# A change to a kernel

A Trainium2 kernel in Tile for eight cores. Each change is traced through the code before it is run; then its result is given, and at the end why.

## The reference

~~~python
import jax, jax.numpy as jnp
from jax import lax
import numpy as np
D_MODEL = 1024
BATCH = 1
SEQ = 1024
DEPTH = 1
DEC_BATCH = 1
DEC_SEQ = 2048
PAST_LEN = 128
GRID_W = 64
N_MEM = 256
HEAD_DIM = 64
N_HEADS = 8
N_KV_HEADS = 2
ATTN_W = N_HEADS * HEAD_DIM
KV_W = N_KV_HEADS * HEAD_DIM
POOL_W = 256
POOL_WINDOWS = (2, 4, 8, 16)
POOL_GROUP = POOL_W // len(POOL_WINDOWS)
N_XHEADS = 4
XATTN_W = N_XHEADS * HEAD_DIM
MIX_W = POOL_W + ATTN_W + XATTN_W
IN_W = 2 * POOL_W + 2 * ATTN_W + 2 * KV_W + 2 * XATTN_W
Q_BLOCK = 128
ROPE_THETA = 10000.0
ROPE_PAIRS = HEAD_DIM // 4
EPS = 1e-6
kernel_name = "hybrid_pool_gqa_memory_encoder"
def rms_norm(x, g):
    xf = x.astype(jnp.float32)
    y = xf * lax.rsqrt(jnp.mean(xf * xf, axis=-1, keepdims=True) + EPS)
    return (y * g.astype(jnp.float32)).astype(x.dtype)
def axial_rope(T):
    rows = T // GRID_W
    row = jnp.repeat(jnp.arange(rows), GRID_W).astype(jnp.float32)
    col = jnp.tile(jnp.arange(GRID_W), rows).astype(jnp.float32)
    freqs = ROPE_THETA ** (-jnp.arange(ROPE_PAIRS, dtype=jnp.float32) / ROPE_PAIRS)
    ang = jnp.stack([row[:, None] * freqs, col[:, None] * freqs], axis=1)
    return jnp.cos(ang), jnp.sin(ang)
def apply_rope(x, cos, sin):
    B, T, H, D = x.shape
    xr = x.astype(jnp.float32).reshape(B, T, H, 2, 2, ROPE_PAIRS)
    a, b = xr[..., 0, :], xr[..., 1, :]
    c, s = cos[None, :, None], sin[None, :, None]
    out = jnp.stack([a * c - b * s, b * c + a * s], axis=-2)
    return out.reshape(B, T, H, D).astype(x.dtype)
def multiscale_pool(u, pool_w, pool_scale):
    B, T, _ = u.shape
    uf = u.astype(jnp.float32)
    cs = jnp.concatenate([jnp.zeros((B, 1, POOL_W), jnp.float32), jnp.cumsum(uf, axis=1)], axis=1)
    t = jnp.arange(T)
    outs = []
    for g, w in enumerate(POOL_WINDOWS):
        lo = jnp.clip(t - w // 2, 0, T)
        hi = jnp.clip(t + w - w // 2, 0, T)
        sl = slice(g * POOL_GROUP, (g + 1) * POOL_GROUP)
        csg = cs[:, :, sl]
        cnt = (hi - lo).astype(jnp.float32)[None, :, None]
        mean = (jnp.take(csg, hi, axis=1) - jnp.take(csg, lo, axis=1)) / cnt
        d = (mean - uf[:, :, sl]).astype(u.dtype)
        outs.append(jnp.einsum('btc,cd->btd', d, pool_w[g]))
    return jnp.concatenate(outs, axis=-1) * pool_scale
def block_self_attention(q, k, v):
    B, T, H, D = q.shape
    G = H // N_KV_HEADS
    nb = T // Q_BLOCK
    qb = q.reshape(B, nb, Q_BLOCK, N_KV_HEADS, G, D).transpose(1, 0, 2, 3, 4, 5)
    scale = D ** -0.5
    def one_block(qblk):
        s = jnp.einsum('bqkgd,bskd->bkgqs', qblk, k, preferred_element_type=jnp.float32) * scale
        p = jax.nn.softmax(s, axis=-1)
        return jnp.einsum('bkgqs,bskd->bqkgd', p.astype(v.dtype), v)
    o = lax.map(one_block, qb)
    return o.transpose(1, 0, 2, 3, 4, 5).reshape(B, T, H * D)
def memory_attention(q, k, v):
    B, T, XH, D = q.shape
    s = jnp.einsum('bthd,bmhd->bhtm', q, k, preferred_element_type=jnp.float32) * (D ** -0.5)
    p = jax.nn.softmax(s, axis=-1)
    return jnp.einsum('bhtm,bmhd->bthd', p.astype(v.dtype), v).reshape(B, T, XH * D)
SPLITS = [int(i) for i in np.cumsum([POOL_W, POOL_W, ATTN_W, KV_W, KV_W, ATTN_W, XATTN_W])]
def hybrid_layer(x, mem, cos, sin, norm_pre, norm_post, w_in, pool_w, pool_scale,
                 q_norm, k_norm, mem_norm, w_mem_kv, w_out):
    B, T, _ = x.shape
    h = rms_norm(x, norm_pre)
    z = jnp.einsum('btd,de->bte', h, w_in)
    u_pool, g_pool, q, k, v, g_attn, q_x, g_x = jnp.split(z, SPLITS, axis=-1)
    pool_out = multiscale_pool(u_pool, pool_w, pool_scale) * jax.nn.silu(g_pool)
    q = apply_rope(rms_norm(q.reshape(B, T, N_HEADS, HEAD_DIM), q_norm), cos, sin)
    k = apply_rope(rms_norm(k.reshape(B, T, N_KV_HEADS, HEAD_DIM), k_norm), cos, sin)
    v = v.reshape(B, T, N_KV_HEADS, HEAD_DIM)
    attn_out = block_self_attention(q, k, v) * jax.nn.silu(g_attn)
    mh = rms_norm(mem, mem_norm)
    kv_m = jnp.einsum('bmd,de->bme', mh, w_mem_kv)
    k_m, v_m = jnp.split(kv_m, [XATTN_W], axis=-1)
    M = mem.shape[1]
    x_out = memory_attention(q_x.reshape(B, T, N_XHEADS, HEAD_DIM),
                             k_m.reshape(B, M, N_XHEADS, HEAD_DIM),
                             v_m.reshape(B, M, N_XHEADS, HEAD_DIM)) * jax.nn.silu(g_x)
    mix = jnp.concatenate([pool_out, attn_out, x_out], axis=-1)
    y = jnp.einsum('bte,ed->btd', mix, w_out)
    return x + rms_norm(y, norm_post)
def run_trunk(x, mem, norm_pre, norm_post, w_in, pool_w, pool_scale,
              q_norm, k_norm, mem_norm, w_mem_kv, w_out):
    cos, sin = axial_rope(x.shape[1])
    for l in range(DEPTH):
        x = hybrid_layer(x, mem, cos, sin, norm_pre[l], norm_post[l], w_in[l], pool_w[l], pool_scale[l],
                         q_norm[l], k_norm[l], mem_norm[l], w_mem_kv[l], w_out[l])
    return x
def setup_float32(seed: int = 0) -> dict:
    key = jax.random.key(0)
    ks = jax.random.split(key, 16)
    f32 = jnp.float32
    def gain(k, shape):
        return 1.0 + 0.02 * jax.random.normal(k, shape, f32)
    return {
        "x_prompt": jax.random.normal(ks[0], (BATCH, SEQ, D_MODEL), f32),
        "x_sample": jax.random.normal(ks[1], (DEC_BATCH, DEC_SEQ, D_MODEL), f32),
        "mem_prompt": jax.random.normal(ks[2], (BATCH, N_MEM, D_MODEL), f32),
        "mem_sample": jax.random.normal(ks[3], (DEC_BATCH, N_MEM, D_MODEL), f32),
        "norm_pre": gain(ks[4], (DEPTH, D_MODEL)),
        "norm_post": gain(ks[5], (DEPTH, D_MODEL)),
        "w_in": jax.random.normal(ks[6], (DEPTH, D_MODEL, IN_W), f32) * D_MODEL ** -0.5,
        "pool_w": jax.random.normal(ks[7], (DEPTH, len(POOL_WINDOWS), POOL_GROUP, POOL_GROUP), f32) * POOL_GROUP ** -0.5,
        "pool_scale": 1.0 + 0.1 * jax.random.normal(ks[8], (DEPTH, POOL_W), f32),
        "q_norm": gain(ks[9], (DEPTH, HEAD_DIM)),
        "k_norm": gain(ks[10], (DEPTH, HEAD_DIM)),
        "mem_norm": gain(ks[11], (DEPTH, D_MODEL)),
        "w_mem_kv": jax.random.normal(ks[12], (DEPTH, D_MODEL, 2 * XATTN_W), f32) * D_MODEL ** -0.5,
        "w_out": jax.random.normal(ks[13], (DEPTH, MIX_W, D_MODEL), f32) * MIX_W ** -0.5,
    }
def reference_float32(x_prompt, x_sample, mem_prompt, mem_sample, norm_pre, norm_post, w_in, pool_w, pool_scale,
              q_norm, k_norm, mem_norm, w_mem_kv, w_out):
    y_prompt = run_trunk(x_prompt, mem_prompt, norm_pre, norm_post, w_in, pool_w, pool_scale,
                         q_norm, k_norm, mem_norm, w_mem_kv, w_out)
    y_sample = run_trunk(x_sample, mem_sample, norm_pre, norm_post, w_in, pool_w, pool_scale,
                         q_norm, k_norm, mem_norm, w_mem_kv, w_out)
    return (y_prompt, y_sample)
_drawn_inputs = setup_float32
def setup_float32(seed=0):
    import zlib
    import numpy as np
    out = dict(_drawn_inputs(seed))
    spreads = {}
    factors = {'norm_pre': 2.757, 'norm_post': 3.824, 'q_norm': 8.0, 'k_norm': 8.0, 'mem_norm': 8.0}
    for name, (base, spread) in spreads.items():
        noise = np.random.default_rng([zlib.crc32(name.encode()), seed]).standard_normal(out[name].shape)
        drawn = base * np.exp(spread * noise) if base else spread * noise
        out[name] = __import__('jax').numpy.asarray(drawn.astype(out[name].dtype))
    for name, factor in factors.items():
        out[name] = (out[name] * factor).astype(out[name].dtype)
    return out
def setup_inputs():
    return {k: jnp.asarray(v).astype(jnp.bfloat16) for k, v in setup_float32(0).items()}
def reference(**inputs):
    out = reference_float32(**{k: v.astype(jnp.float32) for k, v in inputs.items()})
    return jax.tree.map(lambda v: v.astype(jnp.bfloat16), out)
~~~

## The kernel

This version passes the check below.

~~~python
import numpy as np
import concourse.bass as bass
from concourse import mybir
from concourse.libnrt import get_dma_mask_from_physical, logical_to_physical_core_id, physical_to_logical_core_id
F32 = mybir.dt.float32
F16 = mybir.dt.float16
BF16 = mybir.dt.bfloat16
AF = mybir.ActivationFunctionType
OP = mybir.AluOpType
AX = mybir.AxisListType
GROUPS = [list(range(8))]
EPS = 1e-6
def input_shard_spec():
    ax = ("core_a", "core_b", "hbm")
    return {
        "mem_prompt": (None, ax, None),
        "mem_sample": (None, ax, None),
    }
def rope_tables():
    freqs = 10000.0 ** (-np.arange(16, dtype=np.float64) / 16)
    tab = np.zeros((8, 128, 3, 2, 64), np.float32)
    p = np.arange(128)
    for c in range(8):
        for j, t in enumerate((256 * c + p, 256 * c + 128 + p, 128 * c + p)):
            row = (t // 64)[:, None] * freqs
            col = (t % 64)[:, None] * freqs
            tab[c, :, j, 0] = np.concatenate([np.cos(row), np.cos(row), np.cos(col), np.cos(col)], 1)
            tab[c, :, j, 1] = np.concatenate([-np.sin(row), np.sin(row), -np.sin(col), np.sin(col)], 1)
    return tab.reshape(8, 128, 384)
def edge_tables():
    tab = np.ones((8, 128, 2, 5, 8), np.float32)
    for c in range(8):
        for half in range(2):
            for hi in range(2):
                w = (2, 4, 8, 16)[2 * half + hi]
                for e, (T, t0) in enumerate(((2048, 256 * c), (2048, 256 * c + 248), (1024, 128 * c), (1024, 128 * c + 120))):
                    t = t0 + np.arange(8)
                    cnt = np.clip(t + w // 2, 0, T) - np.clip(t - w // 2, 0, T)
                    tab[c, hi * 64:hi * 64 + 64, half, e] = w / cnt
                tab[c, hi * 64:hi * 64 + 64, half, 4] = 1.0 / w
    return tab.reshape(8, 128, 80)
def halo_masks():
    m = np.ones((8, 96, 1), np.float32)
    m[0, 64:72] = 0
    m[0, 80:88] = 0
    m[7, 72:80] = 0
    m[7, 88:96] = 0
    return m
U0, GP0, Q0, K0, GA0, QX0, GX0 = 0, 256, 512, 1024, 1280, 1792, 2048
TC = (8, 136, 280)
KP, VP, KM, VMEM = 0, 256, 388, 516
NT = 416
def mates(arm):
    node, phys = divmod(arm, 128)
    logical = physical_to_logical_core_id(phys, node)
    return [node * 128 + logical_to_physical_core_id(logical - logical % 8 + r, node, trn_type="TRN2") for r in range(8)]
def routes(arm):
    m = mates(arm)
    assert all(k // 8 == arm // 8 for k in m)
    return m.index(arm), m[0] % 128, get_dma_mask_from_physical(arm % 128, m[0] % 128)
def kernel(tc, ins, outs):
    nc = tc.nc
    xp, xs = ins["x_prompt"], ins["x_sample"]
    rope_d = nc.inline_tensor(rope_tables(), name="rope_tab")
    edge_d = nc.inline_tensor(edge_tables(), name="edge_tab")
    mask_d = nc.inline_tensor(halo_masks(), name="halo_mask")
    ident_d = nc.inline_tensor(np.eye(128, dtype=np.float16), name="ident_tab")
    from contextlib import ExitStack
    from itertools import chain
    es = ExitStack()
    with es:
        st = es.enter_context(tc.sbuf_pool(name="st", bufs=1))
        wk = es.enter_context(tc.sbuf_pool(name="wk", bufs=2))
        wk1 = es.enter_context(tc.sbuf_pool(name="wk1", bufs=1))
        pp = es.enter_context(tc.sbuf_pool(name="pp", bufs=6))
        wpool = tc.sbuf_pool(name="wpool", bufs=1)
        wp = wpool.__enter__()
        psA = es.enter_context(tc.psum_pool(name="psA", bufs=2))
        psB = es.enter_context(tc.psum_pool(name="psB", bufs=2))
        psC = es.enter_context(tc.psum_pool(name="psC", bufs=2))
        psD = es.enter_context(tc.psum_pool(name="psD", bufs=2))
        x_t = [st.tile([128, 1024], BF16, name=f"x{j}") for j in range(3)]
        x3 = st.tile([96, 1024], BF16, name="x3")
        ident = st.tile([128, 128], F16, name="ident")
        g18 = st.tile([18, 128], BF16, name="g18")
        nrm_qk = st.tile([128, 2, 64], BF16, name="nrm_qk")
        nc.scalar.dma_start(out=ident[:], in_=ident_d[:, :])
        nc.scalar.dma_start(out=g18[0:8, :], in_=ins["norm_pre"][0].rearrange("(a p) -> a p", p=128))
        nc.scalar.dma_start(out=g18[8:16, :], in_=ins["mem_norm"][0].rearrange("(a p) -> a p", p=128))
        nc.scalar.dma_start(out=g18[16:18, :], in_=ins["pool_scale"][0].rearrange("(a p) -> a p", p=128))
        nc.scalar.dma_start(out=nrm_qk[:, 1, :], in_=ins["k_norm"][0:1, :].broadcast_to([128, 64]))
        nc.scalar.dma_start(out=nrm_qk[:, 0, :], in_=ins["q_norm"][0:1, :].broadcast_to([128, 64]))
        pid = nc.sync.partition_id()
        nc.sync.dma_start(out=x_t[0][:], in_=xs[0, bass.ds(pid * 256, 128), :])
        nc.sync.dma_start(out=x_t[1][:], in_=xs[0, bass.ds(pid * 256 + 128, 128), :])
        w_in = wp.tile([128, 8, 2304], BF16, name="w_in")
        w_in_d = ins["w_in"][0].rearrange("(kt p) n -> p kt n", p=128)
        def load_w(c0, n):
            return nc.sync.dma_start(out=w_in[:, :, c0:c0 + n], in_=w_in_d[:, :, c0:c0 + n])
        load_w(K0, 256)
        rope = st.tile([128, 3, 2, 64], F32, name="rope")
        nc.sync.dma_start(out=rope[:].rearrange("p a b c -> p (a b c)"), in_=rope_d[bass.ds(pid, 1), :, :].rearrange("a p f -> (a p) f"))
        load_w(Q0, 512)
        nc.sync.dma_start(out=x_t[2][:], in_=xp[0, bass.ds(pid * 128, 128), :])
        nc.sync.dma_start(out=x3[0:32, :], in_=ins["mem_prompt"][0])
        nc.sync.dma_start(out=x3[32:64, :], in_=ins["mem_sample"][0])
        nc.sync.dma_start(out=x3[64:72, :], in_=xp[0, bass.ds((pid * 128 + 1016) % 1024, 8), :])
        nc.sync.dma_start(out=x3[72:80, :], in_=xp[0, bass.ds((pid * 128 + 128) % 1024, 8), :])
        nc.sync.dma_start(out=x3[80:88, :], in_=xs[0, bass.ds((pid * 256 + 2040) % 2048, 8), :])
        nc.sync.dma_start(out=x3[88:96, :], in_=xs[0, bass.ds((pid * 256 + 256) % 2048, 8), :])
        mask = st.tile([96, 1], F32, name="mask")
        nc.sync.dma_start(out=mask[:], in_=mask_d[bass.ds(pid, 1), :, :].rearrange("a p f -> (a p) f"))
        w_mem = wp.tile([128, 8, 512], BF16, name="w_mem")
        nc.sync.dma_start(out=w_mem[:], in_=ins["w_mem_kv"][0].rearrange("(kt p) n -> p kt n", p=128))
        load_w(GA0, 512)
        pw = st.tile([128, 2, 128], BF16, name="pw")
        edge = st.tile([128, 2, 5, 8], F32, name="edge")
        w_out = st.tile([128, 8, 1024], BF16, name="w_out")
        gpost = st.tile([128, 1024], BF16, name="gpost")
        def behind(send, *dmas):
            for dma in dmas:
                tc.add_manual_dep(dma.ins, send.ins.name, mybir.DependencyInfo(mybir.DependencyClass.Sync, mybir.DependencyReason.DATA), reason="send first")
        def loads2(send):
            behind(send, load_w(QX0, 512), load_w(U0, 512))
        def loads3(send):
            pwd = ins["pool_w"][0].rearrange("(f b) c d -> b c f d", b=2)
            behind(
                send,
                nc.sync.dma_start(out=edge[:].rearrange("p a b c -> p (a b c)"), in_=edge_d[bass.ds(pid, 1), :, :].rearrange("a p f -> (a p) f")),
                *[nc.sync.dma_start(out=pw[b * 64:b * 64 + 64, :, b * 64:b * 64 + 64], in_=pwd[b]) for b in range(2)],
                nc.sync.dma_start(out=w_out[:], in_=ins["w_out"][0].rearrange("(kt p) n -> p kt n", p=128)),
                nc.sync.dma_start(out=gpost[:], in_=ins["norm_post"][0:1, :].broadcast_to([128, 1024])),
            )
        nhalf = st.tile([128, 16], F32, name="nhalf")
        nc.gpsimd.memset(nhalf[:], -0.5)
        warm = st.tile([128, 1], F32, name="warm")
        nc.gpsimd.memset(warm[:], 1.0)
        nc.gpsimd.tensor_tensor(warm[:], warm[:], nhalf[:, 0:1], OP.pow)
        nc.vector.memset(pw[:], 0.0)
        zero = st.tile([128, 512], F16, name="zero")
        nc.vector.memset(zero[:], 0.0)
        sS = st.tile([128, 512], F16, name="sS")
        sV = st.tile([128, 264], F16, name="sV")
        sP = st.tile([128, 772], F16, name="sP")
        nc.vector.memset(sS[:], 1.0)
        nc.vector.memset(sP[:, KP:VP], 1.0)
        nc.vector.memset(sP[:, VP:KM], 2.0)
        nc.vector.memset(sP[:, KM:772], 0.0)
        nc.vector.memset(sV[:], 2.0)
        GS = st.tile([128, 8, 512], F16, name="GS")
        GV = st.tile([128, 8, 264], F16, name="GV")
        GP = st.tile([128, 8, 772], F16, name="GP")
        QA = [st.tile([128, 4, 128], F16, name=f"QA{j}") for j in range(3)]
        QB = [st.tile([128, 4, 128], F16, name=f"QB{j}") for j in range(3)]
        for j in range(3):
            nc.vector.memset(QA[j][64:65, :, :], 0.0)
            nc.vector.memset(QB[j][0:64, :, :], 0.0)
        gT = st.tile([128, 18], F32, name="gT")
        ps = psC.tile([128, 512], F32, name="c")
        nc.tensor.matmul(ps[:, 0:18], lhsT=g18[:], rhs=ident[0:18, 0:18], start=True, stop=True)
        nc.vector.tensor_copy(gT[:], ps[:, 0:18])
        psch = st.tile([128, 2], F32, name="psch")
        nc.vector.tensor_scalar(psch[:], gT[:, 16:18], 0.5, None, OP.mult)
        swap = nrm_qk[:].rearrange("p a (x b i) -> p a x b i", x=2, b=2)
        nc.vector.tensor_scalar(nrm_qk[:, 0, :], nrm_qk[:, 0, :], 0.125, None, OP.mult)
        tabs = [st.tile([128, 3, 2, 64], F32, name=f"tab{a}") for a in range(2)]
        for a in (1, 0):
            nc.vector.tensor_mul(tabs[a][:, :, 0, :], rope[:, :, 0, :], nrm_qk[:, a, :].unsqueeze(1).broadcast_to([128, 3, 64]))
            tv = tabs[a][:, :, 1, :].rearrange("p j (x b i) -> p j x b i", x=2, b=2)
            rv = rope[:, :, 1, :].rearrange("p j (x b i) -> p j x b i", x=2, b=2)
            for b in range(2):
                nc.vector.tensor_mul(tv[:, :, :, b, :], rv[:, :, :, b, :], swap[:, a, :, 1 - b, :].unsqueeze(1).broadcast_to([128, 3, 2, 16]))
        hT = st.tile([128, 8, NT], F16, name="hT")
        memT = st.tile([128, 8, 64], F16, name="memT")
        def rstd_of(ssq, n, scale, rows=128, tag="rstd"):
            v = wk.tile([128, 16], F32, name="var_" + tag)
            nc.vector.tensor_scalar(v[:rows, :n], ssq, scale, EPS, OP.mult, OP.add)
            r = wk.tile([128, 16], F32, name=tag)
            nc.gpsimd.tensor_tensor(r[:rows, :n], v[:rows, :n], nhalf[:rows, :n], OP.pow)
            return r
        def prep(j):
            x, rows = (x_t[j], 128) if j < 3 else (x3, 96)
            junk = wk1.tile([128, 1024], BF16, name="junk")
            ssq = wk.tile([128, 1], F32, name="ssq")
            nc.scalar.activation(junk[:rows, :], x[:rows, :], AF.Square, accum_out=ssq[:rows, :])
            yield
            r = rstd_of(ssq[:rows, :], 1, 1.0 / 1024, rows)
            if j == 3:
                nc.vector.tensor_mul(r[:96, 0:1], r[:96, 0:1], mask[:])
            yield
            h = wk.tile([128, 1024], F16, name="h")
            nc.vector.tensor_scalar(h[:rows, :], x[:rows, :], r[:rows, 0:1], None, OP.mult)
            yield
            pt = psC.tile([128, 8, 128], F16, name="c")
            for kt in range(8):
                nc.tensor.transpose(pt[:, kt, 0:rows], h[:rows, kt * 128:kt * 128 + 128], ident[:rows, :rows])
            yield
            if j < 3:
                nc.vector.tensor_mul(hT[:, :, TC[j]:TC[j] + 128], pt[:], gT[:, 0:8].unsqueeze(2).broadcast_to([128, 8, 128]))
            else:
                nc.vector.tensor_mul(memT[:], pt[:, :, 0:64], gT[:, 8:16].unsqueeze(2).broadcast_to([128, 8, 64]))
                for src, dst in ((64, 272), (72, 408), (80, 0), (88, 264)):
                    nc.vector.tensor_mul(hT[:, :, dst:dst + 8], pt[:, :, src:src + 8], gT[:, 0:8].unsqueeze(2).broadcast_to([128, 8, 8]))
            yield
        def idle(n):
            for _ in range(n):
                yield
        def tok_mm(ps, j, c0, n):
            for kt in range(8):
                nc.tensor.matmul(ps, lhsT=hT[:, kt, TC[j]:TC[j] + 128], rhs=w_in[:, kt, c0:c0 + n], start=kt == 0, stop=kt == 7)
        def rope_apply(out, z, j, a, nh, eng):
            sq = wk.tile([128, nh * 64], F32, name="sq_%d" % a)
            nc.scalar.activation(sq[:, :nh * 64], z, AF.Square)
            yield
            ss = wk.tile([128, 16], F32, name=f"ss{a}")
            nc.vector.tensor_reduce(ss[:, :nh], sq[:, :nh * 64].rearrange("p (h d) -> p h d", d=64), AX.X, OP.add)
            r = rstd_of(ss[:, :nh], nh, 1.0 / 64, tag=f"rstd_h{a}")
            yield
            t1 = wk.tile([128, nh * 64], F32, name="t1_%d" % a)
            t2 = wk.tile([128, nh * 64], F32, name="t2_%d" % a)
            zv = z.rearrange("p (h d) -> p h d", d=64)
            z5 = z.rearrange("p (h x b i) -> p h x b i", x=2, b=2, i=16)
            t15 = t1[:, :nh * 64].rearrange("p (h d) -> p h d", d=64)
            t25 = t2[:, :nh * 64].rearrange("p (h x b i) -> p h x b i", x=2, b=2, i=16)
            C = tabs[a][:, j, 0, :].unsqueeze(1).broadcast_to([128, nh, 64])
            S = tabs[a][:, j, 1, :].rearrange("p (x b i) -> p x b i", x=2, b=2)
            nc.vector.tensor_mul(t15, zv, C)
            yield
            for b in range(2):
                nc.vector.tensor_mul(t25[:, :, :, b, :], z5[:, :, :, 1 - b, :],
                                     S[:, :, b, :].unsqueeze(1).broadcast_to([128, nh, 2, 16]))
            yield
            eng.tensor_add(t1[:, :nh * 64], t1[:, :nh * 64], t2[:, :nh * 64])
            eng.tensor_mul(out, t15, r[:, :nh].unsqueeze(2).broadcast_to([128, nh, 64]))
            yield
        def kv(j, pool, tag):
            ps = pool.tile([128, 512], F32, name=tag)
            tok_mm(ps[:, 0:256], j, K0, 256)
            kr = wk.tile([128, 128], F16, name="kr")
            yield
            yield from rope_apply(kr[:].rearrange("p (h d) -> p h d", d=64), ps[:, 0:128], j, 1, 2, nc.vector)
            yield from idle(1)
            if j < 2:
                vdst = sV[:, j * 132:j * 132 + 132]
                ka, kb = sS[0:64, j * 128:j * 128 + 128], sS[64:128, 256 + j * 128:256 + j * 128 + 128]
            else:
                vdst = sP[:, VP:VP + 132]
                ka, kb = sP[0:64, 0:128], sP[64:128, 128:256]
            pt = psC.tile([128, 128], F16, name="c")
            nc.tensor.transpose(pt[:], kr[:], ident[:])
            yield
            nc.vector.tensor_copy(ka, pt[0:64, :])
            nc.scalar.copy(kb, pt[64:128, :])
            nc.scalar.copy(vdst.rearrange("p (h d) -> p h d", d=66)[:, :, 0:64], ps[:, 128:256].rearrange("p (h d) -> p h d", d=64))
            yield
        def memkv():
            ps = psC.tile([128, 512], F32, name="c")
            for f in range(2):
                for kt in range(8):
                    nc.tensor.matmul(ps[:, f * 64:f * 64 + 64], lhsT=w_mem[:, kt, f * 128:f * 128 + 128], rhs=memT[:, kt, :], start=kt == 0, stop=kt == 7)
                yield
            nc.scalar.copy(sP[:, KM:KM + 128], ps[:, 0:128])
            ps2 = psC.tile([128, 512], F32, name="c")
            for kt in range(8):
                nc.tensor.matmul(ps2[0:64, 0:256], lhsT=memT[:, kt, :], rhs=w_mem[:, kt, 256:512], start=kt == 0, stop=kt == 7)
            yield
            nc.scalar.copy(sP[0:64, VMEM:VMEM + 256], ps2[0:64, 0:256])
            yield
        def gather(dst, src, stream):
            with tc.collective(replica_groups=GROUPS, shared_outs=[dst[:]], sems=1, stream=stream) as cc:
                (recv,) = cc.sems
                inc = cc.remote_dma_broadcast_einops(dst[:], src[:], remote_sem=recv, repeat="R p f -> S p R f")
                cc.wait_inc(recv, inc, acquire=[dst[:]])
            return cc.last_trigger
        def qproj(j, pool, tag, eng):
            ps = pool.tile([128, 512], F32, name=tag)
            for kt in range(8):
                nc.tensor.matmul(ps[:], lhsT=hT[:, kt, TC[j]:TC[j] + 128], rhs=w_in[:, kt, Q0:Q0 + 512], start=kt == 0, stop=kt == 7)
                if kt % 2:
                    yield
            qr = wk.tile([128, 4, 2, 64], F16, name="qr")
            yield from rope_apply(qr[:].rearrange("p a b d -> p b a d"), ps[:], j, 0, 8, eng)
            yield from idle(3)
            pt = psC.tile([128, 4, 128], F16, name="c")
            for p in range(4):
                nc.tensor.transpose(pt[:, p, :], qr[:, p, :, :].rearrange("p b d -> p (b d)"), ident[:])
            yield
            nc.scalar.copy(QA[j][0:64, :, :], pt[0:64, :, :])
            nc.vector.tensor_copy(QB[j][64:128, :, :], pt[64:128, :, :])
            yield
        gate = [st.tile([128, 768], F16, name=f"gate{j}") for j in range(3)]
        def silu2(out, z, n):
            t = wk.tile([128, 512], F32, name="tanh")
            nc.scalar.activation(t[:, :n], z, AF.Tanh, scale=0.5)
            yield
            nc.vector.scalar_tensor_tensor(out, t[:, :n], 1.0, z, OP.add, OP.mult)
        def gates(j):
            for c0, n, o in ((GA0, 512, 0), (GX0, 256, 512)):
                ps = psC.tile([128, 512], F32, name="c")
                for kt in range(8):
                    nc.tensor.matmul(ps[:, 0:n], lhsT=hT[:, kt, TC[j]:TC[j] + 128], rhs=w_in[:, kt, c0:c0 + n], start=kt == 0, stop=kt == 7)
                    if kt % 2:
                        yield
                yield from silu2(gate[j][:, o:o + n], ps[:, 0:n], n)
                yield
        QX = st.tile([128, 2, NT], F16, name="QX")
        def feat_mm(ps, c0):
            for kt in range(8):
                nc.tensor.matmul(ps[:, 0:NT], lhsT=w_in[:, kt, c0:c0 + 128], rhs=hT[:, kt, :], start=kt == 0, stop=kt == 7)
                if kt % 2:
                    yield
        def qx():
            for f in range(2):
                ps = psC.tile([128, 512], F32, name="c")
                yield from feat_mm(ps, QX0 + f * 128)
                nc.scalar.mul(QX[:, f, :], ps[:, 0:NT], 0.125)
                yield
        mixP = st.tile([128, 2, NT], F16, name="mixP")
        def pool():
            for f in range(2):
                ps = psC.tile([128, 512], F32, name="c")
                yield from feat_mm(ps, GP0 + f * 128)
                gp = wk.tile([128, NT], F16, name="gp")
                yield from silu2(gp[:], ps[:, 0:NT], NT)
                yield
                ps = psC.tile([128, 512], F32, name="c")
                yield from feat_mm(ps, U0 + f * 128)
                u = wk.tile([128, NT], F32, name="u")
                nc.scalar.copy(u[:], ps[:, 0:NT])
                yield
                s = wk.tile([128, NT], F32, name="s0")
                nc.gpsimd.tensor_add(s[:, 1:NT], u[:, 0:NT - 1], u[:, 1:NT])
                lo, hi = 1, NT
                if f == 0:
                    s2 = wk.tile([128, NT], F32, name="s1")
                    nc.gpsimd.tensor_add(s2[64:128, 2:NT - 1], s[64:128, 1:NT - 2], s[64:128, 3:NT])
                    yield
                    nc.gpsimd.tensor_copy(s[64:128, 2:NT - 1], s2[64:128, 2:NT - 1])
                else:
                    s2 = wk.tile([128, NT], F32, name="s1")
                    nc.gpsimd.tensor_add(s2[:, 2:NT - 1], s[:, 1:NT - 2], s[:, 3:NT])
                    yield
                    s = wk.tile([128, NT], F32, name="s0")
                    nc.gpsimd.tensor_add(s[:, 4:NT - 3], s2[:, 2:NT - 5], s2[:, 6:NT - 1])
                    s2 = wk.tile([128, NT], F32, name="s1")
                    yield
                    nc.gpsimd.tensor_add(s2[64:128, 8:NT - 8], s[64:128, 4:NT - 12], s[64:128, 12:NT - 4])
                    nc.gpsimd.tensor_copy(s[64:128, 8:NT - 8], s2[64:128, 8:NT - 8])
                for e, c in enumerate((8, 256, 280, 400)):
                    nc.gpsimd.tensor_mul(s[:, c:c + 8], s[:, c:c + 8], edge[:, f, e, :])
                yield
                d = wk.tile([128, NT], F16, name="d")
                nc.vector.scalar_tensor_tensor(d[:, 8:408], s[:, 8:408], edge[:, f, 4, 0:1], u[:, 8:408], OP.mult, OP.subtract)
                ps = psC.tile([128, 512], F32, name="c")
                yield from idle(4)
                nc.tensor.matmul(ps[:, 8:408], lhsT=pw[:, f, :], rhs=d[:, 8:408], start=True, stop=True)
                yield
                nc.vector.scalar_tensor_tensor(mixP[:, f, 8:408], ps[:, 8:408], psch[:, f:f + 1], gp[:, 8:408], OP.mult, OP.mult)
                yield
        nk = (16, 16, 8)
        def keys(j, b, kt):
            if j < 2:
                r, i = kt // 2, kt % 2
                k = GS[0:65, r, i * 128:i * 128 + 128] if b == 0 else GS[:, r, 256 + i * 128:256 + i * 128 + 128]
                v = GV[:, r, i * 132 + b * 66:i * 132 + b * 66 + 65]
            else:
                k = GP[0:65, kt, 0:128] if b == 0 else GP[:, kt, 128:256]
                v = GP[:, kt, VP + b * 66:VP + b * 66 + 65]
            return k, v
        def keys4(j, b, c):
            if j < 2:
                return GS[0:65, 2 * c:2 * c + 2, 0:256] if b == 0 else GS[:, 2 * c:2 * c + 2, 256:512]
            return GP[0:65, 4 * c:4 * c + 4, 0:128] if b == 0 else GP[:, 4 * c:4 * c + 4, 128:256]
        def maxes():
            post = []
            for j in range(3):
                nch = nk[j] // 4
                for b in range(2):
                    Q = QA[j][0:65] if b == 0 else QB[j][:]
                    mx = wk.tile([128, 4, 4], F32, name="mx")
                    for h in range(4):
                        for c in range(nch):
                            ps = psA.tile([128, 512], F32, name="a")
                            nc.tensor.matmul(ps[:], lhsT=Q[:, h, :], rhs=keys4(j, b, c), start=True, stop=True)
                            nc.vector.reduce_max(mx[:, h, c:c + 1], ps[:], AX.X)
                            yield
                            if post:
                                next(post[0], None) or post.pop()
                    post.append(max_row(j, b, mx[:, :, 0:nch]))
            for _ in post[0]:
                yield
        def max_row(j, b, mx):
            mneg = wk.tile([128, 4], F16, name="mneg")
            nc.vector.tensor_reduce(mneg[:], mx, AX.X, OP.max, negate=True)
            for _ in range(2):
                yield True
            ps = psA.tile([128, 512], F32, name="a")
            for h in range(4):
                nc.tensor.matmul(ps[0:65, h * 128:h * 128 + 128], lhsT=mneg[:, h:h + 1].broadcast_to([128, 65]), rhs=ident[:], start=True, stop=True)
            if b == 0:
                nc.scalar.copy(QA[j][64:65, :, :].rearrange("p h q -> p (h q)"), ps[64:65, :])
            else:
                nc.scalar.copy(QB[j][0:1, :, :].rearrange("p h q -> p (h q)"), ps[0:1, :])
            yield True
        mixT = [st.tile([128, 6, 128], F16, name=f"mixT{j}") for j in range(3)]
        def attend():
            todo = [(j, b, kt) for j in range(3) for b in range(2) for kt in range(nk[j])]
            ready, ends = [], []
            acc = None
            def scores(j, b, kt):
                Q = QA[j][0:65] if b == 0 else QB[j][:]
                ps = psB.tile([128, 512], F32, name="b")
                nc.tensor.matmul(ps[:], lhsT=keys(j, b, kt)[0], rhs=Q.rearrange("p h q -> p (h q)"), start=True, stop=True)
                P = pp.tile([128, 4, 128], F16, name="P")
                nc.scalar.activation(P[:].rearrange("p h q -> p (h q)"), ps[:], AF.Exp)
                ready.append(P)
            scores(*todo[0])
            scores(*todo[1])
            for i, (j, b, kt) in enumerate(todo):
                if kt == 0:
                    acc = psD.tile([128, 4, 65], F32, name="d")
                    nc.tensor.matmul(acc[:].rearrange("p h d -> p (h d)"), lhsT=zero[:, 0:128], rhs=zero[:, 0:260], start=True, stop=False, skip_group_check=True)
                if i + 2 < len(todo):
                    scores(*todo[i + 2])
                P = ready.pop(0)
                for h in range(4):
                    nc.tensor.matmul(acc[:, h, :], lhsT=P[:, h, :], rhs=keys(j, b, kt)[1], start=False, stop=kt == nk[j] - 1, skip_group_check=True)
                if ends:
                    next(ends[0], None) or ends.pop()
                if kt == nk[j] - 1:
                    ends.append(finish(j, b, acc))
                yield
            for _ in ends[0]:
                yield
        done = set()
        def finish(j, b, acc):
            rs = wk.tile([128, 4], F32, name="rs")
            nc.vector.reciprocal(rs[:], acc[:, :, 64])
            mix = wk.tile([128, 4, 64], F16, name="mix")
            for h in range(4):
                nc.vector.scalar_tensor_tensor(mix[:, h, :], acc[:, h, 0:64], rs[:, h:h + 1], gate[j][:, (b * 4 + h) * 64:(b * 4 + h) * 64 + 64], OP.mult, OP.mult)
            yield True
            pt = psD.tile([128, 2, 128], F16, name="d")
            for i in range(2):
                nc.tensor.transpose(pt[:, i, :], mix[:, 2 * i:2 * i + 2, :].rearrange("p h d -> p (h d)"), ident[:])
            nc.vector.tensor_copy(mixT[j][:, 2 * b:2 * b + 2, :], pt[:])
            done.add((j, b))
            yield True
        VM = st.tile([128, 2, 2, 256], F16, name="VM")
        def mem_values():
            for q in range(4):
                for s in range(2):
                    src = GP[32 * s:32 * s + 32, :, VMEM:VMEM + 256].rearrange("p (t q) f -> p t q f", q=4)[:, :, q, :]
                    nc.sync.dma_start(out=VM[32 * q:32 * q + 32, s, :, :], in_=src)
        def memattn(j):
            s = 1 if j < 2 else 0
            mneg = wk.tile([128, 4], F32, name="mnegx")
            l = wk.tile([128, 4], F32, name="l")
            P = wk.tile([128, 4, 256], F16, name="Px")
            for h in range(4):
                f, o = h // 2, h % 2 * 64
                ps = psC.tile([128, 512], F32, name="c")
                nc.tensor.matmul(ps[:, 0:256], lhsT=QX[o:o + 64, f, TC[j]:TC[j] + 128],
                                 rhs=GP[o:o + 64, :, KM + f * 64 + s * 32:KM + f * 64 + s * 32 + 32], start=True, stop=True)
                nc.vector.tensor_reduce(mneg[:, h:h + 1], ps[:, 0:256], AX.X, OP.max, negate=True)
                nc.scalar.activation(P[:, h, :], ps[:, 0:256], AF.Exp, bias=mneg[:, h:h + 1], accum_out=l[:, h:h + 1])
                yield
            pt = psC.tile([128, 8, 128], F16, name="c")
            for h in range(4):
                for t in range(2):
                    nc.tensor.transpose(pt[:, 2 * h + t, :], P[:, h, t * 128:t * 128 + 128], ident[:])
            yield
            PT = wk.tile([128, 8, 128], F16, name="PT")
            nc.vector.tensor_copy(PT[:], pt[:])
            yield
            acc = psC.tile([128, 4, 64], F32, name="c")
            for h in range(4):
                for t in range(2):
                    nc.tensor.matmul(acc[:, h, :], lhsT=PT[:, 2 * h + t, :], rhs=VM[:, s, t, h * 64:h * 64 + 64], start=t == 0, stop=t == 1)
            yield
            rs = wk.tile([128, 4], F32, name="rsx")
            nc.vector.reciprocal(rs[:], l[:])
            nc.vector.tensor_scalar(rs[:], rs[:], 0.5, None, OP.mult)
            yield
            mix = wk.tile([128, 4, 64], F16, name="mixx")
            for h in range(4):
                nc.vector.scalar_tensor_tensor(mix[:, h, :], acc[:, h, :], rs[:, h:h + 1], gate[j][:, 512 + h * 64:512 + h * 64 + 64], OP.mult, OP.mult)
            yield
            pt = psC.tile([128, 2, 128], F16, name="c")
            for i in range(2):
                nc.tensor.transpose(pt[:, i, :], mix[:, 2 * i:2 * i + 2, :].rearrange("p h d -> p (h d)"), ident[:])
            nc.vector.tensor_copy(mixT[j][:, 4:6, :], pt[:])
            yield
        def to_rank0(dst, src, stream):
            engines = [routes(k) for k in range(512)]
            with tc.collective(replica_groups=GROUPS, shared_outs=[dst[:]], sems=1, stream=stream) as cc:
                (recv,) = cc.sems
                for arm in tc.SwitchCoreId([mybir.EngineType.Pool]):
                    rank, home, mask = engines[int(arm)]
                    cc.remote_dma_fused([bass.RemoteDMATransfer(
                        dma_engine_mask=mask, srcs=[src[:]],
                        dsts=[bass.Dst(dst[:, rank, :], rid=arm.pa.rid, pnc=home % 8, write_sem=recv.sem)])])
                    if rank == 0:
                        cc.wait_inc(recv, sum(bin(routes(m)[2]).count("1") for m in mates(int(arm))), acquire=[dst[:]])
        def outproj(j, pool, tag):
            ps = [pool.tile([128, 512], F32, name=tag) for _ in range(2)]
            for i, kt in enumerate((0, 1, 6, 7, 2, 3, 4, 5)):
                lhsT = mixP[:, kt, TC[j]:TC[j] + 128] if kt < 2 else mixT[j][:, kt - 2, :]
                for n in range(2):
                    nc.tensor.matmul(ps[n][:], lhsT=lhsT, rhs=w_out[:, kt, n * 512:n * 512 + 512], start=i == 0, stop=i == 7)
                yield
            ssq = wk.tile([128, 2], F32, name="ssqy")
            junk = wk1.tile([128, 1024], BF16, name="junk")
            for n in range(2):
                nc.scalar.activation(junk[:, 0:512], ps[n][:], AF.Square, accum_out=ssq[:, n:n + 1])
            yield
            nc.vector.tensor_add(ssq[:, 0:1], ssq[:, 0:1], ssq[:, 1:2])
            r = rstd_of(ssq[:, 0:1], 1, 1.0 / 1024, tag="rstd_y")
            yield
            y = wk.tile([128, 1024], F16, name="y")
            ob = wk.tile([128, 1024], BF16, name="ob")
            for n in range(2):
                c = slice(n * 512, n * 512 + 512)
                nc.vector.scalar_tensor_tensor(y[:, c], ps[n][:], r[:, 0:1], gpost[:, c], OP.mult, OP.mult)
                nc.vector.tensor_add(ob[:, c], y[:, c], x_t[j][:, c])
            yield
            to_rank0(R[j], ob, f"o{j}")
            if j < 2:
                dst = outs[1][0].rearrange("(r t p) f -> t p r f", t=2, p=128)[j]
            else:
                dst = outs[0][0].rearrange("(r p) f -> p r f", p=128)
            nc.sync.dma_start(out=dst, in_=R[j][:], cond=pid < 1)
        def run(*gens):
            for g in gens:
                for _ in g:
                    pass
        R = []
        top, att = maxes(), attend()
        q = [qproj(0, psB, "b", nc.vector), qproj(1, psB, "b", nc.gpsimd), qproj(2, psC, "c", nc.gpsimd)]
        g = [gates(j) for j in range(3)]
        def some(gen, n):
            for _ in range(n):
                next(gen)
        fixed = tc.manual_schedule(engines={mybir.EngineType.PE})
        fixed.__enter__()
        kvs = [kv(0, psA, "a"), kv(1, psA, "a"), kv(2, psC, "c")]
        run(prep(0), prep(1))
        some(kvs[0], 1)
        some(kvs[1], 1)
        some(q[0], 4)
        some(q[1], 2)
        run(kvs[0])
        some(q[1], 2)
        run(kvs[1])
        gather(GS, sS, "s")
        loads2(gather(GV, sV, "v"))
        some(g[0], 4)
        run(prep(2), prep(3), q[0])
        def lane1():
            yield from q[1]
            yield from q[2]
            yield from qx()
            yield from memattn(0)
            yield from pool()
        def lane2():
            yield from g[0]
            yield from kvs[2]
            yield from memkv()
            loads3(gather(GP, sP, "p"))
            mem_values()
            for j in (1, 2):
                yield from g[j]
        def lane3():
            wpool.__exit__(None, None, None)
            rp = es.enter_context(tc.sbuf_pool(name="rp", bufs=1, reuse_waits="tile"))
            R.extend(rp.tile([128, 8, 1024], BF16, name=f"R{j}") for j in range(3))
            while (0, 1) not in done:
                yield
            yield from outproj(0, psC, "c")
            yield from memattn(1)
            yield from memattn(2)
            while (1, 1) not in done:
                yield
            yield from outproj(1, psA, "a")
        def lanes():
            a, b = lane1(), lane2()
            live = [a, b]
            while live:
                for g in list(live):
                    try:
                        next(g)
                        yield
                    except StopIteration:
                        live.remove(g)
            yield from lane3()
        work, due = lanes(), 0.0
        for i in range(80 + 22):
            next(top, None)
            if i == 12:
                fixed.__exit__(None, None, None)
            if i >= 22:
                next(att, None)
            due += 1.25 if i < 22 else 2
            while due >= 1:
                due -= 1
                next(work, None)
        run(top, work)
        tail = outproj(2, psC, "c")
        some(tail, 6)
        run(att, tail)
~~~

## The check

Each version is built for the chip and then run in the instruction-level simulator with its race detector on. The run must end, and the outputs must be finite and agree with the reference within bounds. A version can fail by a data race, a semaphore race, a deadlock, NaN or inf, wrong values, a read of memory that it has not written, or a refusal by the build. The simulator fills memory that was never written with NaN and refuses most reads of bytes that still belong to an earlier tile. Tile gives a tile its slot at its first write; tiles of one tag take their slots in the order in which the code first writes them, while other ready work may be reordered; a deadlock over slots is found when the kernel is built.

## Change 1, to the kernel above

~~~diff
--- before.py
+++ after.py
@@ -101,6 +101,7 @@
         rope = st.tile([128, 3, 2, 64], F32, name="rope")
         nc.sync.dma_start(out=rope[:].rearrange("p a b c -> p (a b c)"), in_=rope_d[bass.ds(pid, 1), :, :].rearrange("a p f -> (a p) f"))
         load_w(Q0, 512)
+        load_w(GA0, 512)
         nc.sync.dma_start(out=x_t[2][:], in_=xp[0, bass.ds(pid * 128, 128), :])
         nc.sync.dma_start(out=x3[0:32, :], in_=ins["mem_prompt"][0])
         nc.sync.dma_start(out=x3[32:64, :], in_=ins["mem_sample"][0])
@@ -112,7 +113,6 @@
         nc.sync.dma_start(out=mask[:], in_=mask_d[bass.ds(pid, 1), :, :].rearrange("a p f -> (a p) f"))
         w_mem = wp.tile([128, 8, 512], BF16, name="w_mem")
         nc.sync.dma_start(out=w_mem[:], in_=ins["w_mem_kv"][0].rearrange("(kt p) n -> p kt n", p=128))
-        load_w(GA0, 512)
         pw = st.tile([128, 2, 128], BF16, name="pw")
         edge = st.tile([128, 2, 5, 8], F32, name="edge")
         w_out = st.tile([128, 8, 1024], BF16, name="w_out")
@@ -131,14 +131,14 @@
                 nc.sync.dma_start(out=w_out[:], in_=ins["w_out"][0].rearrange("(kt p) n -> p kt n", p=128)),
                 nc.sync.dma_start(out=gpost[:], in_=ins["norm_post"][0:1, :].broadcast_to([128, 1024])),
             )
+        zero = st.tile([128, 512], F16, name="zero")
+        nc.vector.memset(zero[:], 0.0)
         nhalf = st.tile([128, 16], F32, name="nhalf")
         nc.gpsimd.memset(nhalf[:], -0.5)
         warm = st.tile([128, 1], F32, name="warm")
         nc.gpsimd.memset(warm[:], 1.0)
         nc.gpsimd.tensor_tensor(warm[:], warm[:], nhalf[:, 0:1], OP.pow)
         nc.vector.memset(pw[:], 0.0)
-        zero = st.tile([128, 512], F16, name="zero")
-        nc.vector.memset(zero[:], 0.0)
         sS = st.tile([128, 512], F16, name="sS")
         sV = st.tile([128, 264], F16, name="sV")
         sP = st.tile([128, 772], F16, name="sP")
@@ -162,19 +162,12 @@
         psch = st.tile([128, 2], F32, name="psch")
         nc.vector.tensor_scalar(psch[:], gT[:, 16:18], 0.5, None, OP.mult)
         swap = nrm_qk[:].rearrange("p a (x b i) -> p a x b i", x=2, b=2)
-        nc.vector.tensor_scalar(nrm_qk[:, 0, :], nrm_qk[:, 0, :], 0.125, None, OP.mult)
         tabs = [st.tile([128, 3, 2, 64], F32, name=f"tab{a}") for a in range(2)]
-        for a in (1, 0):
-            nc.vector.tensor_mul(tabs[a][:, :, 0, :], rope[:, :, 0, :], nrm_qk[:, a, :].unsqueeze(1).broadcast_to([128, 3, 64]))
-            tv = tabs[a][:, :, 1, :].rearrange("p j (x b i) -> p j x b i", x=2, b=2)
-            rv = rope[:, :, 1, :].rearrange("p j (x b i) -> p j x b i", x=2, b=2)
-            for b in range(2):
-                nc.vector.tensor_mul(tv[:, :, :, b, :], rv[:, :, :, b, :], swap[:, a, :, 1 - b, :].unsqueeze(1).broadcast_to([128, 3, 2, 16]))
         hT = st.tile([128, 8, NT], F16, name="hT")
         memT = st.tile([128, 8, 64], F16, name="memT")
         def rstd_of(ssq, n, scale, rows=128, tag="rstd"):
             v = wk.tile([128, 16], F32, name="var_" + tag)
-            nc.vector.tensor_scalar(v[:rows, :n], ssq, scale, EPS, OP.mult, OP.add)
+            nc.gpsimd.tensor_scalar(v[:rows, :n], ssq, scale, EPS, OP.mult, OP.add)
             r = wk.tile([128, 16], F32, name=tag)
             nc.gpsimd.tensor_tensor(r[:rows, :n], v[:rows, :n], nhalf[:rows, :n], OP.pow)
             return r
@@ -437,8 +430,8 @@
             rs = wk.tile([128, 4], F32, name="rs")
             nc.vector.reciprocal(rs[:], acc[:, :, 64])
             mix = wk.tile([128, 4, 64], F16, name="mix")
-            for h in range(4):
-                nc.vector.scalar_tensor_tensor(mix[:, h, :], acc[:, h, 0:64], rs[:, h:h + 1], gate[j][:, (b * 4 + h) * 64:(b * 4 + h) * 64 + 64], OP.mult, OP.mult)
+            nc.vector.tensor_mul(mix[:], acc[:, :, 0:64], rs[:].unsqueeze(2).broadcast_to([128, 4, 64]))
+            nc.vector.tensor_mul(mix[:], mix[:], gate[j][:, b * 256:b * 256 + 256].rearrange("p (h d) -> p h d", d=64))
             yield True
             pt = psD.tile([128, 2, 128], F16, name="d")
             for i in range(2):
@@ -483,8 +476,8 @@
             nc.vector.tensor_scalar(rs[:], rs[:], 0.5, None, OP.mult)
             yield
             mix = wk.tile([128, 4, 64], F16, name="mixx")
-            for h in range(4):
-                nc.vector.scalar_tensor_tensor(mix[:, h, :], acc[:, h, :], rs[:, h:h + 1], gate[j][:, 512 + h * 64:512 + h * 64 + 64], OP.mult, OP.mult)
+            nc.vector.tensor_mul(mix[:], acc[:], rs[:].unsqueeze(2).broadcast_to([128, 4, 64]))
+            nc.vector.tensor_mul(mix[:], mix[:], gate[j][:, 512:768].rearrange("p (h d) -> p h d", d=64))
             yield
             pt = psC.tile([128, 2, 128], F16, name="c")
             for i in range(2):
@@ -504,25 +497,33 @@
                         cc.wait_inc(recv, sum(bin(routes(m)[2]).count("1") for m in mates(int(arm))), acquire=[dst[:]])
         def outproj(j, pool, tag):
             ps = [pool.tile([128, 512], F32, name=tag) for _ in range(2)]
-            for i, kt in enumerate((0, 1, 6, 7, 2, 3, 4, 5)):
+            order = (0, 1, 6, 7, 2, 3, 4, 5)
+            def part(i, n):
+                kt = order[i]
                 lhsT = mixP[:, kt, TC[j]:TC[j] + 128] if kt < 2 else mixT[j][:, kt - 2, :]
-                for n in range(2):
-                    nc.tensor.matmul(ps[n][:], lhsT=lhsT, rhs=w_out[:, kt, n * 512:n * 512 + 512], start=i == 0, stop=i == 7)
+                nc.tensor.matmul(ps[n][:], lhsT=lhsT, rhs=w_out[:, kt, n * 512:n * 512 + 512], start=i == 0, stop=i == 7)
+            for i in range(6):
+                part(i, 0)
+                part(i, 1)
                 yield
             ssq = wk.tile([128, 2], F32, name="ssqy")
             junk = wk1.tile([128, 1024], BF16, name="junk")
             for n in range(2):
+                part(6, n)
+                part(7, n)
                 nc.scalar.activation(junk[:, 0:512], ps[n][:], AF.Square, accum_out=ssq[:, n:n + 1])
-            yield
-            nc.vector.tensor_add(ssq[:, 0:1], ssq[:, 0:1], ssq[:, 1:2])
+                yield
+            nc.gpsimd.tensor_add(ssq[:, 0:1], ssq[:, 0:1], ssq[:, 1:2])
             r = rstd_of(ssq[:, 0:1], 1, 1.0 / 1024, tag="rstd_y")
             yield
             y = wk.tile([128, 1024], F16, name="y")
             ob = wk.tile([128, 1024], BF16, name="ob")
-            for n in range(2):
-                c = slice(n * 512, n * 512 + 512)
-                nc.vector.scalar_tensor_tensor(y[:, c], ps[n][:], r[:, 0:1], gpost[:, c], OP.mult, OP.mult)
-                nc.vector.tensor_add(ob[:, c], y[:, c], x_t[j][:, c])
+            lo, hi = slice(0, 512), slice(512, 1024)
+            nc.scalar.mul(y[:, hi], ps[1][:], r[:, 0:1])
+            nc.vector.scalar_tensor_tensor(y[:, lo], ps[0][:], r[:, 0:1], gpost[:, lo], OP.mult, OP.mult)
+            nc.vector.tensor_add(ob[:, lo], y[:, lo], x_t[j][:, lo])
+            nc.vector.tensor_mul(y[:, hi], y[:, hi], gpost[:, hi])
+            nc.vector.tensor_add(ob[:, hi], y[:, hi], x_t[j][:, hi])
             yield
             to_rank0(R[j], ob, f"o{j}")
             if j < 2:
@@ -534,28 +535,38 @@
             for g in gens:
                 for _ in g:
                     pass
+        def some(gen, n):
+            for _ in range(n):
+                next(gen)
         R = []
         top, att = maxes(), attend()
         q = [qproj(0, psB, "b", nc.vector), qproj(1, psB, "b", nc.gpsimd), qproj(2, psC, "c", nc.gpsimd)]
         g = [gates(j) for j in range(3)]
-        def some(gen, n):
-            for _ in range(n):
-                next(gen)
         fixed = tc.manual_schedule(engines={mybir.EngineType.PE})
         fixed.__enter__()
         kvs = [kv(0, psA, "a"), kv(1, psA, "a"), kv(2, psC, "c")]
+        warmup = psC.tile([128, 512], F32, name="c")
+        for _ in range(14):
+            nc.tensor.matmul(warmup[:], lhsT=zero[:, 0:128], rhs=zero[:], start=True, stop=True)
         run(prep(0), prep(1))
+        nc.vector.tensor_scalar(nrm_qk[:, 0, :], nrm_qk[:, 0, :], 0.125, None, OP.mult)
+        for a in (1, 0):
+            nc.vector.tensor_mul(tabs[a][:, :, 0, :], rope[:, :, 0, :], nrm_qk[:, a, :].unsqueeze(1).broadcast_to([128, 3, 64]))
+            tv = tabs[a][:, :, 1, :].rearrange("p j (x b i) -> p j x b i", x=2, b=2)
+            rv = rope[:, :, 1, :].rearrange("p j (x b i) -> p j x b i", x=2, b=2)
+            for b in range(2):
+                nc.vector.tensor_mul(tv[:, :, :, b, :], rv[:, :, :, b, :], swap[:, a, :, 1 - b, :].unsqueeze(1).broadcast_to([128, 3, 2, 16]))
         some(kvs[0], 1)
         some(kvs[1], 1)
         some(q[0], 4)
-        some(q[1], 2)
         run(kvs[0])
         some(q[1], 2)
         run(kvs[1])
         gather(GS, sS, "s")
         loads2(gather(GV, sV, "v"))
+        some(q[1], 2)
         some(g[0], 4)
-        run(prep(2), prep(3), q[0])
+        run(q[0])
         def lane1():
             yield from q[1]
             yield from q[2]
@@ -563,7 +574,9 @@
             yield from memattn(0)
             yield from pool()
         def lane2():
+            yield from prep(2)
             yield from g[0]
+            yield from prep(3)
             yield from kvs[2]
             yield from memkv()
             loads3(gather(GP, sP, "p"))
@@ -594,13 +607,13 @@
                         live.remove(g)
             yield from lane3()
         work, due = lanes(), 0.0
-        for i in range(80 + 22):
+        for i in range(80 + 20):
             next(top, None)
             if i == 12:
                 fixed.__exit__(None, None, None)
-            if i >= 22:
+            if i >= 20:
                 next(att, None)
-            due += 1.25 if i < 22 else 2
+            due += 1.25 if i < 20 else 2
             while due >= 1:
                 due -= 1
                 next(work, None)
~~~

### Trace

1. The diff, in order.
 - `load_w(GA0, 512)` moves earlier on the sync queue. The `zero` memset moves ahead of the other memsets.
 - The `tabs` arithmetic moves from setup to after `run(prep(0), prep(1))`.
 - `rstd_of`'s scale and add go from VectorE to GpSimd (`var_*` tiles).
 - `finish` and `memattn` form `mix` with two multiplies each.
 - `outproj` is split by `part(i, n)`. The `ssq` add goes to GpSimd and the upper half of `y` to `nc.scalar.mul`.
 - `some` moves up. A `warmup` tile (psC, tag `c`) takes 14 matmuls.
 - `q[1]`'s second pair of steps moves after the gathers. `prep(2)` and `prep(3)` move into `lane2`.
 - The driver's constant 22 becomes 20 in three places.

2. Loads and setup. `GA0` covers columns 1280 to 1792 of `w_in`, the same bytes as before. `zero` is written before `warmup` and before `attend`. `tabs` are written before `run(kvs[0])` reaches `tabs[a][:, j, 0, :]`. `some(kvs[0], 1)` stops at the yield after `kr`, and `some(q[0], 4)` stops inside the matmul loop. No table is read early.

3. GpSimd operands. `ssq` and `ss` passed to `rstd_of` are `wk` SBUF tiles, and so is `ssqy`. The Trainium skill's PSUM page bars GpSimd from PSUM, and none of these lies there.

4. Multiplies in `finish`. `tensor_mul(mix, acc, rs)` has one PSUM input and one SBUF input, then `mix * gate` has two SBUF inputs starting at partition 0. `b * 256` equals `(b * 4 + h) * 64` at h = 0. The f16 rounding between them is small. In `memattn`, 512:768 matches the former slices.

5. `outproj`. Each `ps[n]` gets `start` at i = 0 and `stop` at i = 7, and the two tiles are separate banks. In the tail, `some(tail, 6)` covers kt 0, 1, 6, 7, 2, 3. The last two need `mixT[2]` from `finish(2, 0)`. The loop is 100 trips and `att` starts at 20, so it takes 80 steps. `finish(2, 0)` is queued at step 71 and its second part runs at step 73, inside them. kt 4 and 5 are emitted after `run(att)`. The order holds.

6. `warmup` in psC. The first `c` tile is the `gT` one and the second is `warmup`. It has no reader, so it can be released after its last matmul, and `prep(0)`'s `pt` takes the slot freed by `tensor_copy(gT...)`. No cycle arises here.

7. Does moving `prep(2)` and `prep(3)` let a reader go first? Count `lane1` steps. `q[1]` has 10 left (5 rope, 3 idle, transposes, copies), steps 1 to 10. `q[2]` is 11 to 24, `qx` 25 to 34, and `memattn(0)` starts at 35. In `lane2`, `prep(2)` is 1 to 5, the rest of `g[0]` 6 to 13, `prep(3)` 14 to 18, `kvs[2]` 19 to 27, `memkv` 28 to 31, and the GP gather is at 32. `q[2]` reads `hT` at 11 after the write at 5. `qx` reads the halos at 25 after the write at 18. `memattn(0)` reads `GP` at 35 after the gather at 32.

8. Can psC deadlock there? At step 26 `kvs[2]`'s `pt` wants a slot while its own `ps` and `qx`'s `ps` are held. `fixed.__exit__` runs at i = 12, after 15 work steps, so PE order is no longer pinned by step 26. `qx`'s remaining matmuls and `nc.scalar.mul(QX...)` need nothing from `kvs[2]`, and the `vdst` copy out of `kvs[2]`'s `ps` does not need `pt`. A slot comes free.

9. The driver constant: does `attend` still read `QA` and `QB` after the max rows are written? For j = 0, `nch` = 4, so each b takes 16 steps of `top`. Chunks of b = 0 run at i = 0 to 15. At i = 16 `post.append(max_row(...))` happens and the first b = 1 chunk is emitted.
 The generator advances at i = 17 (`mneg`), 18 (second yield) and 19 (matmul and copy into `QA[0][64:65]`).
 `attend` first runs at i = 20, after `next(top, None)`. So `scores(*todo[0])` sees row 64. b = 0 closes by one trip.

10. The same for b = 1. Its chunks run at i = 16 to 31. At i = 20 the old generator is exhausted and `ends`-style `post.pop()` empties the list. At i = 32 the b = 1 row is appended; it advances at 33 (`mneg`), 34 (second yield), 35 (copy into `QB[0][0:1]`).
 `attend` runs its loop index n at i = 20 + n and calls `scores(*todo[i + 2])`. `todo[16]` is (0, 1, 0), so it is issued at n = 14, i = 34. `next(top)` at 34 only reaches the second yield.
 So `scores(0, 1, 0)` is emitted one trip before the copy into `QB[0][0:1]`. With 22 it fell at i = 36, after 35.

11. What does that read find? `nc.vector.memset(QB[j][0:64, :, :], 0.0)` filled the rows, so it is written memory and no unwritten read. Tile then orders the later copy behind this read as a write-after-read, so there is no race either. The row holding minus the maximum is zero, and `sS`'s row of ones multiplies zero. The scores for key tile 0 lack the shift.

12. Size of the unshifted scores. `q_norm` and `k_norm` carry factor 8 each, with 0.125 on q. The dot product of 64 terms has a spread near 8 · 8 · 0.125 · 8 = 64. `P` is F16, whose limit 65504 is about exp(11). Over 128 keys and 512 query columns many scores pass 11, so `AF.Exp` writes inf into `P`.
 In `acc`, column 64 becomes inf. `reciprocal` gives 0, and inf times 0 in `finish` is NaN.

13. A second place. For j = 1, b = 0 the chunks are i = 32 to 47, with append at 48 and copy at 51. `todo[32]` is scored at n = 30, i = 50. It misses `QA[1][64:65]` in the same way, where the memset also left 0. At n = 31, i = 51, the copy comes first, so only single key tiles are spoiled.

14. Weighing. The slot, lane and operand changes all close. The shift from 22 to 20 fixes the program order of a read ahead of its write, so it fails on every schedule. The forecast is inf in `P` for (0, 1, 0), then NaN in the attention heads of b = 1, as the first failure.

Verdict before the run: it produces NaN or inf (chance of passing: 3 in 100).

### Result

The version produced NaN or inf.

~~~text
concourse.bass_interp.WorkerFailure: Worker process crashed during simulation: 1 (exit code 1), 2 (exit code 1), 3 (exit code 1), 4 (exit code 1), 5 (exit code 1), 6 (exit code 1), 7 (exit code 1), 8 (exit code 1)
Worker 1 raised bass_rust.NonfiniteError: dt.float32@b_781_set:[[512, 128], [1, 512]]_acted has 5426 nonfinite elements, 8.2794189453125%
(The other workers' errors are in this exception's `raised`, and on stderr.)
~~~

## Trying a fix

Step 10 found it, and step 13 its twin. All eight workers stop; worker 1 names `b_781`, a `psB` score tile under `Exp`. Its 8.28 percent nonfinite share, 5426 of 65536, fits unshifted scores of spread 64 passing float32's exponent limit of about 88.7, before F16's limit in step 12.

~~~diff
--- before.py
+++ after.py
@@ -386,6 +386,5 @@
             mneg = wk.tile([128, 4], F16, name="mneg")
             nc.vector.tensor_reduce(mneg[:], mx, AX.X, OP.max, negate=True)
-            for _ in range(2):
-                yield True
+            yield True
             ps = psA.tile([128, 512], F32, name="a")
             for h in range(4):
~~~

With one yield fewer, the maximum rows are copied at trips 18, 34, 50, 66, 74 and 81. Their first scores are issued at 20, 34, 50, 66, 82 and 90, and `next(top)` precedes `next(att)` within a trip, so all six copies come first. The start at 20 stays. Each row's `psA` tile moves one chunk earlier but waits only for `mneg`, so a slot cycle is unlikely; a value fault hidden behind the NaN is the remaining risk. Chance of passing: 93 in 100.

The patched version passed the check.

The run confirms that the patch cures the fault in the simulator (the patched version was not run on a chip): all six rows are emitted before their first scores, and `attend` still starts at 20. It gives up one chunk of `maxes` between `mneg` and the row's matmul. For (0, 1), (1, 0) and (1, 1), copy and first scores share a trip, so they rest on `next(top, None)` preceding `next(att, None)`. Restoring 22 would also mend it, at the cost of the earlier start.

## Why change 1 failed

Tile keeps a read that the code emits first ahead of a later write of the same bytes, so program order alone decides whether a score sees its row. With 22, the first scores of (0, 1), (1, 0) and (1, 1) fell at 36, 52 and 68, one trip after their copies at 35, 51 and 67. That one trip was the whole protection, and 20 took two.

On a chip the harm is real, not run: the program itself omits the shift for those key tiles, so their weights disagree with the rest of the softmax even where exp does not overflow.

The trace in hindsight. Step 10 decided it. Recounted, the copies at 19, 35 and 51, the scores at 20, 34 and 50, `finish(2, 0)` at steps 71 to 73 and the lane counts of step 7 all stand. Step 13 stops short: (1, 1, 0) is scored at 66 before its copy at 67, and so misses as well. The same yield in `max_row` mends all three places. The run stopped at the fp32 value, so the NaN forecast in steps 12 and 14 was not reached. The patched version, which keeps the other edits, settles the doubts of steps 5 to 8 for the simulator only.

To carry over. When a change shifts the start of one interleaved generator against another, recount the trip of each producer's last write and each consumer's first read for every (j, b), including the consumer's look-ahead of two. A pre-zeroed row hides a missed write from the unwritten-memory check.
